# A change to a kernel

A Trainium2 kernel in raw Bass. Each change is traced through the code before it is run; then its result is given, and at the end why.

## The inputs

From the reference program:

~~~python
D_MODEL = 1024
BATCH = 1
SEQ = 512
DEPTH = 2
DEC_BATCH = 8
DEC_SEQ = 1
PAST_LEN = 2048
PAGE_SIZE = 128
N_META = 16
N_MIXERS = 2
N_ATTN_LAYERS = (DEPTH + 1) // 2
N_SSD_LAYERS = DEPTH // 2
N_HEADS = 16
HEAD_DIM = D_MODEL // N_HEADS
N_KV_HEADS = 4
N_IDX_HEADS = 8
IDX_DIM = 64
TOPK_MAX = 256
Q_BLOCK = 128
Q_DIM = N_HEADS * HEAD_DIM
KV_DIM = N_KV_HEADS * HEAD_DIM
QI_DIM = N_IDX_HEADS * IDX_DIM
ATTN_IN_DIM = Q_DIM + 2 * KV_DIM + QI_DIM + IDX_DIM + N_IDX_HEADS
D_INNER = 2 * D_MODEL
SSD_HEAD_DIM = 64
SSD_HEADS = D_INNER // SSD_HEAD_DIM
SSD_GROUPS = 4
HEADS_PER_GROUP = SSD_HEADS // SSD_GROUPS
D_STATE = 128
CONV_W = 4
CONV_DIM = D_INNER + 2 * SSD_GROUPS * D_STATE
SSD_IN_DIM = D_INNER + CONV_DIM + SSD_HEADS
CHUNK = 128
FFN_HIDDEN = 2816
EPS = 1e-6
kernel_name = 'dsa_ssd_macaron_meta_hybrid_step'
~~~

The reference program's inputs, by name, type and shape:

~~~text
x_prompt: float32 [1, 512, 1024]
x_sample: float32 [8, 1, 1024]
cache_k: float32 [1, 161, 128, 4, 64]
cache_v: float32 [1, 161, 128, 4, 64]
cache_kidx: float32 [1, 161, 128, 64]
page_table: int32 [8, 16]
state_ssm: float32 [1, 8, 32, 64, 128]
state_conv: float32 [1, 8, 3, 3072]
meta_tokens: float32 [16, 1024]
norm_ffn_a: float32 [2, 1024]
w_ffn_a_in: float32 [2, 1024, 5632]
w_ffn_a_out: float32 [2, 2816, 1024]
norm_mix: float32 [2, 1024]
norm_ffn_b: float32 [2, 1024]
w_ffn_b_in: float32 [2, 1024, 5632]
w_ffn_b_out: float32 [2, 2816, 1024]
w_attn_in: float32 [1, 1024, 2120]
q_norm: float32 [1, 64]
k_norm: float32 [1, 64]
kidx_norm: float32 [1, 64]
w_attn_out: float32 [1, 1024, 1024]
w_ssd_in: float32 [1, 1024, 5152]
conv_w: float32 [1, 4, 3072]
conv_b: float32 [1, 3072]
dt_bias: float32 [1, 32]
a_log: float32 [1, 32]
d_skip: float32 [1, 32]
gate_norm: float32 [1, 2048]
w_ssd_out: float32 [1, 2048, 1024]
~~~

## The kernel

This version passes the check below. Parts that the changes do not touch are left out, as marked.

~~~python
from contextlib import ExitStack
import numpy as np
import concourse.bass as bass
from concourse import mybir
F32 = mybir.dt.float32
F32R = mybir.dt.float32r
BF16 = mybir.dt.bfloat16
I32 = mybir.dt.int32
U32 = mybir.dt.uint32
ALU = mybir.AluOpType
ACT = mybir.ActivationFunctionType
AX = mybir.AxisListType
ds = bass.ds
P = 128
D = 1024
DT = D // P
META, SEQ, S = 16, 512, 8
T = META + SEQ
N = T + S
H = N // 2
# ... lines 21 to 23 left out
NH, NKV, REP, HD = 16, 4, 4, 64
NIH = 8
# ... lines 26 to 29 left out
NPG = PAST // PAGE
TOPK_P, TOPK_S = 128, 256
NORMED = [K0, K0 + 1] + list(range(QT))
PICK = 2 * (len(NORMED) - 1)
HROWS = 2 * len(NORMED)
# ... lines 35 to 39 left out
BIG = 1e30
GONE = -3e38
# ... lines 42 to 49 left out
    for g, kt in enumerate(GROUPS):
# ... lines 51 to 65 left out
class Chain:
    def __init__(self, eng, sem):
        self.eng, self.sem, self.n, self.at = eng, sem, 0, 0
    def link(self, ins):
        ins.then_inc(self.sem, 1)
        self.n += 1
        self.eng.wait_ge(self.sem, self.n + self.at)
    def mark(self, ins):
        ins.then_inc(self.sem, 1)
        self.n += 1
        return self.n
    def after(self, n):
        self.eng.wait_ge(self.sem, n)
# ... lines 79 to 85 left out
def build(nc, I, O, upto=99):
# ... lines 87 to 91 left out
    acc = ctx.enter_context(nc.psum_tensor("acc", [P, 8, 512], F32))
# ... lines 93 to 95 left out
    scr = sb("scr", [P, 4, N])
    silu_a, hid = scr[:, 0:2], scr[:, 2:4]
    sq, ssum, rstd = sb("sq", [P, N]), sb("ssum", [P, N]), sb("rstd", [P, N])
    gains = sb("gains", [P, 6, DT])
    ones = sb("ones", [P, P])
    epsc = sb("epsc", [P, 1])
# ... lines 102 to 126 left out
    bias = sb("bias", [P, 4, T], F32, core_ctx)
# ... lines 128 to 133 left out
    headsquare = sp3[:].rearrange("p a n -> p (a n)")[:, 0:5 * N].rearrange("p (a n) -> p a n", a=5)
    sraw = scr[:, 2:4, 0:4 * P]
# ... lines 136 to 164 left out
    top8 = sb("top8", [P, NIH], F32, att_ctx)
    scs = sb("scs", [P, S, NPG + 1], F32, att_ctx)
    keys, kmask = sb("keys", [P, S, NPG + 1], I32, att_ctx), sb("kmask", [P, S, NPG + 1], I32, att_ctx)
    khi, klo = sb("khi", [P, S, NPG + 1], F32, att_ctx), sb("klo", [P, S, NPG + 1], F32, att_ctx)
    rank = sb("rank", [P, S, NPG + 1], F32, att_ctx)
    tie_b = sb("tie_b", [P, S], BF16, att_ctx)
    cnt_b = sb("cnt_b", [P, S], BF16, att_ctx)
    cand, step = sb("cand", [P, S], F32, att_ctx), sb("step", [P, S], F32, att_ctx)
# ... lines 173 to 178 left out
    hit = kmask[:].bitcast(F32)
# ... lines 180 to 212 left out
    def halves(ap):
        return ap.rearrange("p (h n) -> p h n", h=2)
# ... lines 215 to 220 left out
    def chunks(eng, count, body, chain=None, per=0):
# ... lines 222 to 236 left out
        base, count = BASE[section], COUNT[section]
        def load(i, u, wait=True):
# ... lines 239 to 291 left out
        base, count = BASE[section], COUNT[section]
# ... lines 293 to 300 left out
        base, count = BASE[section], COUNT[section]
# ... lines 302 to 306 left out
        count = COUNT[section] - (0 if ahead else 1)
# ... lines 308 to 343 left out
        base, count = BASE[section], COUNT[section]
# ... lines 345 to 354 left out
        base, count = BASE[section], COUNT[section]
# ... lines 356 to 376 left out
    def dve_normed_out(dve, chain, section, dst, k, count, first=0, tiles=2):
# ... lines 378 to 405 left out
    def pool_sumsq(pool, chain, k, section, tiles=1):
        for t in range(DT):
# ... lines 408 to 413 left out
            ins = nc.gpsimd.tensor_tensor(ssum[:], ssum[:], sq[:], ALU.add)
# ... lines 415 to 427 left out
        base, gb, count = BASE[f"in{f}{g}"], GBASE[f, g], COUNT[f"in{f}{g}"]
# ... lines 429 to 475 left out
        count = COUNT[section] if count is None else count
# ... lines 477 to 510 left out
    pool_loaded = [sem("pool_loaded0"), sem("pool_loaded1")]
    kv_used = sem("kv_used")
# ... lines 513 to 515 left out
    ki_sq, ki_sum, ki_ready = sem("ki_sq"), sem("ki_sum"), sem("ki_ready")
    tile_done, tile_read, own_read = sem("tile_done"), sem("tile_read"), sem("own_read")
    hw_turned, hw_copied = sem("hw_turned"), sem("hw_copied")
    v_turned, v_copied, att_made = sem("v_turned"), sem("v_copied"), sem("att_made")
    dots_done, relu_done, wsum_done = sem("dots_done"), sem("relu_done"), sem("wsum_done")
    sdots_done, sdots_read = sem("sdots_done"), sem("sdots_read")
    count_asked, count_done = sem("count_asked"), sem("count_done")
    sscore_done, sscore_copied = sem("sscore_done"), sem("sscore_copied")
    sside = sem("sside")
    sraw_done, sraw_ready = sem("sraw_done"), sem("sraw_ready")
# ... lines 526 to 536 left out
    dve_side = sem("dve_side")
# ... lines 538 to 541 left out
    spread = bias[:].rearrange("p a n -> p (a n)")[0:HROWS, 0:HROWS * HD]
    QTILES = [(j, META + (j - 1) * P, META + j * P) for j in range(1, 5)]
    PACKS = [(j, a) for j, _, _ in QTILES for a in range(2)]
    PAIRS = [(j, a, r) for j, a in PACKS for r in range(REP)]
    VBLOCKS = [(c, META + c * P, P) for c in range(4)] + [(4, 0, META)]
# ... lines 547 to 553 stand in the diff
        return ap[:, 0:w].rearrange("p (a n) -> p a n", a=2 if w > 512 else 1)
    def half_rows(b):
# ... lines 556 to 565 left out
    def sp_keys(sp, pair):
        for q in range(2):
            s = 2 * pair + q
            sp.wait_ge(kv_used, s + 1)
# ... lines 570 to 587 left out
    def pe_attention_in(pe):
# ... lines 589 to 608 left out
        def tile(p, t, beside=None):
            n = ATT_IN + p
            if t == 0:
                pe.wait_ge(wl_ready, n + 1)
                pe.wait_ge(tile_read, p - 3) if p > 3 else pe.wait_ge(epilogue_done, ATT_IN + 2 + CREDIT)
            elif p > 3:
                pe.wait_ge(epilogue_done, n + CREDIT)
            for kt in range(DT):
                mm = products(n, kt, t, 4 + 2 * t)
                if kt == DT - 1:
                    mm.then_inc(chunk_done if t else tile_done, 1)
                if beside:
                    beside(kt)
# ... lines 622 to 631 left out
        def turn_weights():
            pe.wait_ge(ki_sq, 2)
            for c, first, m in VBLOCKS:
                first, m = (first, m) if c < 4 else (T, S)
                nc.tensor.transpose(acc[0:m, 3, c * NIH:(c + 1) * NIH], hT[HD:HD + NIH, KI0, first:first + m],
                                    ident[HD:HD + NIH, HD:HD + NIH])
            nc.tensor.matmul(acc[:, 3, 64:96], swap[:], hT[:, QI0:QI0 + QIT, T:N], start=True, stop=True).then_inc(hw_turned, 1)
        def dots(j, i):
            _, q0, w = QTILES[j - 1]
            v = (j - 1) * NIH + i
            half, slot = (i % 2) * HD, v % 2
            if v >= 16:
                pe.wait_ge(relu_done, max(v - 1, 2 * NIH) + SBANKS)
            elif v >= 2:
                pe.wait_ge(relu_done, v - 1)
            else:
# ... lines 648 to 655 stand in the diff
                                      kid[half:half + HD, b * (w // parts):(b + 1) * (w // parts)], start=True, stop=True)
            mm.then_inc(dots_done, 1)
        def cached_dots(kt):
            if kt == 0:
                pe.wait_ge(kic_loaded, 16 * S * NPG)
                pe.wait_ge(hw_copied, 3)
                pe.wait_ge(relu_done, 2 * NIH)
            if kt >= SBANKS:
                return
# ... lines 665 to 674 stand in the diff
            if kt == 4:
                pe.wait_ge(relu_done, 2 * NIH + SBANKS)
            for g in range(4 * (kt - 4), 4 * (kt - 3)):
                mm = nc.tensor.matmul(acc[:, 1, g * S:(g + 1) * S], srelu[:, g::NPG], wz, start=True, stop=True)
            if kt == DT - 1:
                mm.then_inc(sdots_done, 1)
        def own_dots():
            for s in range(S):
# ... lines 683 to 701 stand in the diff
        block(1, 2)
# ... lines 703 to 709 left out
        tile(4, 0, lambda kt: dots(1, kt))
        tile(4, 1, lambda kt: dots(2, kt))
        tile(5, 0, cached_dots)
        tile(5, 1, weighted_dots)
# ... lines 714 to 730 stand in the diff
                                      start=(t == 0), stop=(t == 1), tile_position=(0, 32 * q))
        mm.then_inc(kv_used, 1)
    def pe_attention(pe):
# ... lines 734 to 738 left out
                                      start=True, stop=True)
# ... lines 740 to 748 stand in the diff
        def own_scores():
            for s in range(S):
                for t in range(2):
# ... lines 752 to 779 stand in the diff
                mm = nc.tensor.matmul(acc[:, (n % 2) * 2 + h, 0:H], spread[:, n * P:(n + 1) * P], rstd[0:HROWS, h * H:(h + 1) * H],
# ... lines 781 to 793 left out
        def count(n):
            pe.wait_ge(count_asked, n + 1)
            nc.tensor.matmul(acc[:, 7, 0:S], ones_b[:], cnt_b[:], start=True, stop=True).then_inc(count_done, 1)
# ... lines 797 to 806 left out
                                      p0T[:, a, half_rows(b)], start=True, stop=True)
# ... lines 808 to 826 stand in the diff
                pe.wait_ge(sside, 1)
                nc.tensor.transpose(acc[:, 7, P:2 * P], smax[:], ident[:]).then_inc(sscore_done, 1)
            if step == 2:
                pe.wait_ge(sside, 2)
                nc.tensor.matmul(acc[:, 7, 2 * P:3 * P], ones[:], sdiag[:], start=True, stop=True).then_inc(sscore_done, 1)
            if step == 3:
                pe.wait_ge(sside, 3)
                nc.tensor.matmul(acc[:, 7, 3 * P:4 * P], ones[:], smax[:], start=True, stop=True).then_inc(sscore_done, 1)
# ... lines 835 to 902 left out
            mm.then_inc(r_done, 1)
        def sample_values(s):
            if s:
                pe.wait_ge(spart_ready, s)
            pe.wait_ge(pool_loaded[s % 2], 16 * (NPG // 2 * (S // 2) + s // 2 + 1))
            for i in range(4):
                for q in range(4):
                    r = 4 * q + i
                    mm = nc.tensor.matmul(acc[32 * q:32 * q + 32, 7, 0:256], Ss[:, s, r:r + 2].rearrange("p g h -> p (g h)"),
                                          kv[:, s % 2, r * 256:(r + 1) * 256], start=(i == 0), stop=(i == 3 and q > 0),
                                          tile_position=(0, 32 * q))
            mm.then_inc(kv_used, 1)
            nc.tensor.matmul(acc[0:NH, 7, 0:256], Ss[0:1, s, NPG], vnew[0:1, s], start=False, stop=True).then_inc(spart_done, 1)
        def join_values(s):
            pe.wait_ge(spart_ready, s + 1)
            for t in range(2):
                mm = nc.tensor.matmul(acc[:, 7, 256 + t * 64 + s * 8:256 + t * 64 + s * 8 + 8], spart[:, t * P:(t + 1) * P],
                                      sel[:, 8 * t:8 * t + 8], start=True, stop=True)
            mm.then_inc(spv_done, 1)
        pe.wait_ge(att_made, 4)
        pe.wait_ge(sscore_copied, S + 1)
        for n in range(len(PAIRS) + 5):
            if n < len(PAIRS):
# ... lines 926 to 936 stand in the diff
                    meta_pv(n // 4 - 1)
            if n >= 6 and n % 4 == 2:
# ... lines 939 to 950 stand in the diff
        def relus(j):
            w = QTILES[j - 1][2]
            for i in range(NIH):
                v = (j - 1) * NIH + i
                act.wait_ge(dots_done, v + 1)
                if v >= 2:
                    act.wait_ge(wsum_done, v - 1)
                nc.scalar.activation(flat(neg_s[:, v % 2], w), wide(acc[:, (v % 2) * 2:(v % 2) * 2 + 2], w),
                                     ACT.Relu).then_inc(relu_done, 1)
        rounded(1)
# ... lines 961 to 964 left out
        nc.scalar.activation(scr[0:HD, 0], hT[0:HD, KI0], ACT.Square).then_inc(ki_sq, 1)
        rounded(4)
        act.wait_ge(ki_sum, 1)
        nc.scalar.activation(halves(scr[:, 1]), acc[:, 2:4, 0:H], ACT.Sqrt, bias=epsc[:, 0:1], scale=1.0 / HD).then_inc(ki_sq, 1)
        rounded(5)
        relus(1)
        relus(2)
        rounded(6)
        for b in range(SBANKS):
# ... lines 974 to 1024 stand in the diff
        act.wait_ge(att_made, 2)
        act.wait_ge(sraw_done, 1)
        nc.scalar.copy(Ss[0:1, :, NPG, :], acc[0:1, 0, 0:S * NH].rearrange("p (s h) -> p s h", s=S)).then_inc(sscore_copied, 1)
        def expo(u):
# ... lines 1029 to 1033 left out
            nc.scalar.activation(sp3[:, u % 6, 0:w], sp3[:, u % 6, 0:w], ACT.Exp, bias=rowmin[:, pos:pos + 1],
# ... lines 1035 to 1043 left out
        def out_copy(k):
# ... lines 1045 to 1047 left out
            nc.scalar.copy(hT[:, 4 * a:4 * a + 4, q0:q0 + P], acc[:, 4, :].rearrange("p (r m) -> p r m", r=REP)).then_inc(o_copied, 1)
        def scale_copy(k):
            act.wait_ge(rt_done, k + 1)
            nc.scalar.copy(rT[:, k % 2], acc[32:32 + 2 * REP, 5, 0:P]).then_inc(rt_ready, 1)
        for n in range(len(PAIRS) + 5):
# ... lines 1053 to 1058 left out
                meta_copy(n // 4 - 1)
            if n >= 5 and n % 4 == 1:
# ... lines 1061 to 1071 stand in the diff
                nc.scalar.copy(spart[:], acc[:, 7, 0:256]).then_inc(spart_ready, 1)
        act.wait_ge(so_ready, 4)
# ... lines 1074 to 1076 left out
    def dve_attention(dve, chain):
        def rest(p):
            dve_rest(dve, ATT_IN, 0, p)
        def out(p, t):
# ... lines 1081 to 1085 left out
            bank = (4 if p > 2 else n % 2 * 4) + 2 * t
            last = t == 1 or p == 2
            nc.vector.tensor_tensor(halves(hT[:, 2 * IN_ORDER[p] + t]), acc[:, bank:bank + 2, 0:H], halves(rstd[:]), ALU.mult
# ... lines 1089 to 1096 stand in the diff
                v = (j - 1) * NIH + i
                wt = wtok[:, j - 1, i:i + 1]
                dve.wait_ge(relu_done, v + 1 + (SBANKS if v >= 2 * NIH else 0))
                if i == 0:
                    ins = nc.vector.tensor_scalar(row, neg_s[:, v % 2, 0:w], wt, None, ALU.mult)
                else:
# ... lines 1103 to 1108 stand in the diff
            return chain.mark(nc.vector.max(top8[:], score_row(j)))
        def take_away(j, found):
            chain.after(found)
            return chain.mark(nc.vector.match_replace(score_row(j), top8[:], score_row(j), GONE))
        def rounds(j, first, last):
            for r in range(first, last):
                chain.after(take_away(j, largest(j)))
        def picked(j):
            _, q0, w = QTILES[j - 1]
            row = bias[:, j - 1, 0:w]
            chain.link(nc.vector.tensor_scalar(row, score_row(j), GONE / 1.5, -BIG, ALU.is_gt, ALU.mult))
            if j == 1:
                nc.vector.tensor_tensor(row[:, q0:w], row[:, q0:w], negm[:], ALU.add).then_inc(dve_side, 1)
        def index_keys():
            dve.wait_ge(ki_sq, 2)
# ... lines 1124 to 1126 left out
        def head_weights():
# ... lines 1128 to 1132 left out
            for e in range(2):
                ins = nc.vector.tensor_tensor(wsel.rearrange("p (u z) -> p u z", z=32)[:, :, e * NIH:(e + 1) * NIH],
# ... lines 1135 to 1146 left out
        def own_product():
            dve.wait_ge(sdots_done, SBANKS + 1)
            for e in range(2):
                dots = acc[0:1, 2 * e, 0:32].rearrange("p (s h) -> p s h", h=NIH)
                ins = nc.vector.scalar_tensor_tensor(
# ... lines 1152 to 1169 left out
        def sample_queries():
            dve.wait_ge(ki_sq, 4)
            chain.link(nc.vector.reciprocal(qroot, qroot))
            for t in range(2):
                for half in range(2):
                    rows = half_rows(half)
                    ins = nc.vector.scalar_tensor_tensor(
                        qz[rows, :, t, 8 * t + 4 * half:8 * t + 4 * half + 4], hT[rows, 4 * t:4 * t + 4, T:N].rearrange("p r s -> p s r"),
                        headg[rows, 0:1], qroot[rows].rearrange("p (r s) -> p s r", s=S)[:, :, 4 * t:4 * t + 4], ALU.mult, ALU.mult)
                    ins.then_inc(ki_ready if t and half else dve_side, 1)
# ... lines 1180 to 1191 left out
        nc.vector.tensor_reduce(sel[:], ident[:].rearrange("p (q h) -> p h q", q=4), AX.X, ALU.add).then_inc(dve_side, 1)
        nc.vector.tensor_reduce(in_block[:], ident[:].rearrange("p (i m) -> p i m", m=META), AX.X, ALU.add).then_inc(dve_side, 1)
# ... lines 1194 to 1198 left out
        rest(4)
# ... lines 1200 to 1203 left out
        rest(5)
        dve.wait_ge(hw_turned, 2)
        nc.vector.tensor_copy(wib[0:1].rearrange("p (u e) h -> p u e h", e=2),
                              acc[0:1, 3, P:2 * P].rearrange("p (u z) -> p u z", z=32)[:, :, 0:2 * NIH].rearrange(
                                  "p u (e h) -> p u e h", e=2)).then_inc(dve_side, 1)
# ... lines 1209 to 1236 stand in the diff
        nc.vector.tensor_copy(rep16[:].rearrange("p (i m) -> p i m", m=META),
                              ident[0:META, 0:META].unsqueeze(1).broadcast_to([META, 2 * REP, META])).then_inc(dve_side, 1)
        nc.vector.memset(Ss[:, :, NPG, :], -BIG).then_inc(att_made, 1)
        nc.vector.tensor_copy(spread8.rearrange("p (i d) -> p i d", d=HD),
                              ident[32:32 + 2 * REP, 32:32 + 2 * REP].unsqueeze(2).broadcast_to([2 * REP, 2 * REP, HD])
                              ).then_inc(dve_side, 1)
        dve.wait_ge(v_turned, 1)
        nc.vector.tensor_copy(vnew[0:1].rearrange("p s c -> p (s c)").rearrange("p (b c) -> p b c", b=4), acc[0:1, 4:8, :]
                              ).then_inc(v_copied, 1)
# ... lines 1246 to 1252 stand in the diff
            dve.wait_ge(headspread, n + 1)
            t = NORMED[n]
# ... lines 1255 to 1265 stand in the diff
        dve.wait_ge(first_asked, 1)
        nc.vector.tensor_copy(mask0[:], acc[:, 3, 0:META]).then_inc(dve_side, 1)
        groups = acc[:, 3, 256:512].rearrange("p (a b d) -> p a b d", a=2, b=2)
        inb = in_block[:].rearrange("p (r b) -> p r b", b=2)
        for a in range(2):
            ins = nc.vector.tensor_tensor(vpad[a], groups[:, a].unsqueeze(1).broadcast_to([P, REP, 2, HD]),
                                          inb.unsqueeze(3).broadcast_to([P, REP, 2, HD]), ALU.mult)
            ins.then_inc(att_made if a else dve_side, 1)
        dve.wait_ge(att_made, 4)
        s0 = acc[:, 2, 0:2 * META].rearrange("p (a m) -> p a m", a=2)
        chain.link(nc.vector.scalar_tensor_tensor(neg0[:], s0, -QSCALE, mask0[:].unsqueeze(1).broadcast_to([P, 2, META]),
                                                  ALU.mult, ALU.subtract))
        chain.link(nc.vector.tensor_reduce(min0[:], neg0[:], AX.X, ALU.min))
        nc.vector.tensor_tensor(neg0[:], neg0[:], min0[:].unsqueeze(2).broadcast_to([P, 2, META]), ALU.subtract
# ... lines 1280 to 1321 stand in the diff
            chain.link(nc.vector.tensor_tensor(gt[:], khi[:], over_groups(cand[:]), ALU.is_gt))
            with nc.allow_low_precision(reason="counts up to 17 are exact in bfloat16"):
                nc.vector.tensor_reduce(cnt_b[:], gt[:], AX.X, ALU.add).then_inc(count_asked, 1)
            chain.link(nc.vector.tensor_tensor(rank[:], khi[:], over_groups(cand[:]), ALU.is_equal))
            with nc.allow_low_precision(reason="counts up to 16 are exact in bfloat16"):
                nc.vector.tensor_reduce(tie_b[:], rank[:, :, 0:NPG], AX.X, ALU.add).then_inc(count_asked, 1)
            chain.link(nc.vector.memset(khi[:, :, 0], 0.0))
# ... lines 1329 to 1335 stand in the diff
            chain.link(nc.vector.tensor_scalar(khi[:, :, NPG], acc[:, 7, 32:32 + S], 1.0, None, ALU.mult))
            chain.link(nc.vector.tensor_tensor(khi[:], khi[:], over_groups(step[:]), ALU.is_lt))
            chain.link(nc.vector.tensor_tensor(khi[:], khi[:], rank[:], ALU.mult))
            chain.link(nc.vector.tensor_tensor(khi[:], khi[:], gt[:], ALU.add))
            chain.link(nc.vector.tensor_scalar(khi[:], khi[:], 1.0, BIG, ALU.subtract, ALU.mult))
            dve.wait_ge(sscore_copied, S + 1)
            chain.link(nc.vector.tensor_tensor(Ss[:], Ss[:], khi[:].unsqueeze(3).broadcast_to([P, S, SKEYS, NH]), ALU.add))
            nc.vector.tensor_reduce(smax3, Ss[:].rearrange("p s g h -> p s h g"), AX.X, ALU.max).then_inc(sside, 1)
        def sample_max():
            dve.wait_ge(sscore_done, S + 1)
            chain.link(nc.vector.tensor_reduce(srow[:], acc[:, 7, P:2 * P], AX.X, ALU.max))
            nc.vector.tensor_scalar(sdiag[:], ident[:], srow[:, 0:1], None, ALU.mult).then_inc(sside, 1)
        def sample_less_max():
            dve.wait_ge(sscore_done, S + 2)
            top = acc[:, 7, 2 * P:3 * P].rearrange("p (s h) -> p s h", s=S)
            for s in range(S):
                ins = nc.vector.tensor_tensor(Ss[:, s], Ss[:, s], top[:, s].unsqueeze(1).broadcast_to([P, SKEYS, NH]), ALU.subtract)
                ins.then_inc(sexp_asked, 1)
        def sample_sum():
            dve.wait_ge(sexp_done, 1)
            nc.vector.tensor_reduce(smax3, Ss[:].rearrange("p s g h -> p s h g"), AX.X, ALU.add).then_inc(sside, 1)
# ... lines 1357 to 1363 stand in the diff
            if k >= 2:
                dve.wait_ge(mt_done, k - 1)
            nc.vector.scalar_tensor_tensor(mneg[:, k % 2], acc[:, 6, 0:P].rearrange("p (i m) -> p i m", m=META), -QSCALE,
                                           bias[:, j - 1, 0:META].unsqueeze(1).broadcast_to([P, 2 * REP, META]),
                                           ALU.mult, ALU.subtract).then_inc(mneg_ready, 1)
            dve.wait_ge(mneg_ready, k + 1)
            chain.link(nc.vector.tensor_reduce(mmin[:, k % 2], mneg[:, k % 2], AX.X, ALU.min))
# ... lines 1371 to 1408 left out
        for n in range(len(PAIRS) + 5):
            if n < len(PAIRS):
                if n % 4 == 0:
                    meta_masked(n // 4)
                masked(2 * n)
# ... lines 1414 to 1422 stand in the diff
                scale_out(n // 4 - 2)
            if n in SAMPLE_STEPS:
                SAMPLE_STEPS[n]()
# ... lines 1426 to 1432 left out
    def pool_attention(pool):
        pool_keys_values(pool)
        for t in range(QT):
            pool.wait_ge(at_xh, t + 1)
            nc.gpsimd.tensor_tensor(xl[:, t], hT[:, t], xh[:, t].bitcast(F32), ALU.subtract).then_inc(at_xl, 1)
# ... lines 1438 to 1700 left out
    def act_ssd(act):
# ... lines 1702 to 1707 left out
        def conv_silu(i, u):
            for t in range(2):
                tile = ds(i * 2 + (2 * u + t), 1)
                nc.scalar.activation(xbc[:, tile, 0:T].rearrange("p a n -> p (a n)"), conv[:, t], ACT.Silu,
                                     bias=convb[:, tile]).then_inc(conv_used, 1)
# ... lines 1713 to 1808 left out
    def dve_ssd(dve, chain):
# ... lines 1810 to 1878 left out
        def over_state(s, hf, a, src, ready):
            for g in (2 * hf, 2 * hf + 1):
                h4 = hp[:, hf, g % 2 * GAIN:(g % 2 + 1) * GAIN]
                ins = nc.vector.tensor_tensor(h4, acc[:, 6 - 2 * (s % 2) + a, g * P:(g + 1) * P].unsqueeze(1).broadcast_to([P, GAIN, P]),
# ... lines 1883 to 1909 left out
        both = acc[:, 4, 0:XT * 2 * S].rearrange("p (t s) -> p t s", s=2 * S)
# ... lines 1911 to 1961 left out
        def unit_back(k):
            c, g, m, cols, heads = UNITS[k]
            dve.wait_ge(y_done, k + 1)
            for t in range(GAIN):
                n = g * GAIN + t
                xx = xbc[:, n, cols]
                ins = nc.vector.scalar_tensor_tensor(xx, xx, featp[:, 0, n:n + 1], acc[:, YBANK, t * P:t * P + m], ALU.mult, ALU.add)
# ... lines 1969 to 1999 left out
    def pool_ssd(pool, chain):
        def rest(n):
            slot = n % 2
            pool.wait_ge(wh_ready, n + 1)
            nc.gpsimd.tensor_tensor(wl[:, slot], raw[:, slot], wh[:, slot].bitcast(F32), ALU.subtract).then_inc(wl_ready, 1)
# ... lines 2005 to 2181 left out
        chain = Chain(dve, dve_chain)
# ... lines 2183 to 2213 left out
        chain = Chain(pool, pool_chain)
# ... lines 2215 to 2262 left out
def lay_out_attention(a, L):
    heads = a["w_attn_in"][0]
    q = heads[:, :D].reshape(D, 2, 2, REP, HD).transpose(0, 1, 3, 2, 4).reshape(D, D)
    rest = heads[:, D:]
# ... lines 2267 to 2312 left out
def kernel(**inputs):
# ... lines 2314 to 2317 left out
    ins = {k[3:]: nc.dram_tensor(k, v.shape, mybir.dt.from_np(v.dtype), kind="ExternalInput").ap() for k, v in arrays.items()}
# ... lines 2319 to 2322 left out
~~~

## The check

Each version is built for the chip and then run in the instruction-level simulator with its race detector on. The run must end, and the outputs must be finite and agree with the reference within bounds. A version can fail by a data race, a semaphore race, a deadlock, NaN or inf, wrong values, a read of memory that it has not written, or a refusal by the build. The simulator fills memory that was never written with NaN and refuses most reads of bytes that still belong to an earlier tile.

## Change 1, to the kernel above

~~~diff
--- before.py
+++ after.py
@@ -547,7 +547,10 @@
     QSCALE = HD ** -0.5
     SKEYS = NPG + 1
     SBANKS = NPG * PAGE // (4 * P)
-    EARLY = 2
+    BEFORE = 12
+    STEPS = 32
+    SIDE = (STEPS - BEFORE) // 2
+    VALUES = SIDE + 8
     def wide(ap, w):
         return ap[:, 0:2, 0:w // 2] if w > 512 else ap[:, 0:1, 0:w]
     def flat(ap, w):
@@ -648,8 +651,6 @@
                 pe.wait_ge(ki_ready, 1)
             if v == 16:
                 pe.wait_ge(own_read, 2)
-            if v == 25:
-                pe.wait_ge(ki_sq, 4)
             parts = 2 if w > 512 else 1
             for b in range(parts):
                 mm = nc.tensor.matmul(acc[:, slot * 2 + b, 0:w // parts], hT[half:half + HD, QI0 + i // 2, q0:q0 + P],
@@ -665,10 +666,7 @@
             for u in range(S // 2):
                 mm = nc.tensor.matmul(acc[32 * u:32 * u + 32, kt, :], qs[:, u], kicf[:, u, kt * 4 * P:(kt + 1) * 4 * P],
                                       start=True, stop=True, tile_position=(0, 32 * u))
-            if kt == SBANKS - 1:
-                mm.then_inc(kv_used, 2)
-            else:
-                mm.then_inc(sdots_done, 1)
+            mm.then_inc(kv_used if kt == SBANKS - 1 else sdots_done, 1)
         def weighted_dots(kt):
             if kt < 4:
                 return
@@ -683,19 +681,22 @@
                 half = (s % 2) * HD
                 mm = nc.tensor.matmul(acc[0:1, 2 * (s % 2), s // 2 * NIH:(s // 2 + 1) * NIH], kid[half:half + HD, T + s:T + s + 1],
                                       qs[half:half + HD, s // 2, s % 2 * NIH:(s % 2 + 1) * NIH], start=True, stop=True)
+                if s == S - 2:
+                    mm.then_inc(kv_used, 1)
             mm.then_inc(sdots_done, 1)
-        def sample_squares(kt):
-            if kt == DT - 1:
+        def sample_queries(kt):
+            if kt == 2:
                 pe.wait_ge(ki_sq, 3)
+                pe.wait_ge(relu_done, 4 * NIH + SBANKS)
                 for half in range(2):
                     mm = nc.tensor.matmul(acc[half_rows(half), 3, 0:QT * S], ones[half_rows(half), 0:HD], qsq[half_rows(half)],
                                           start=True, stop=True)
                 mm.then_inc(ki_sum, 1)
-        def first_scores(s, kt):
-            if kt == 3:
-                if s == 0:
-                    pe.wait_ge(ki_ready, 2)
-                    pe.wait_ge(relu_done, 4 * NIH + SBANKS)
+            if kt == 6:
+                pe.wait_ge(ki_ready, 2)
+                pe_raw_scores(pe, 0)
+        def scores(s, kt):
+            if kt == 4:
                 pe_raw_scores(pe, s)
         block(0, 2)
         pe.wait_ge(std_ready, norm + 1)
@@ -714,17 +715,19 @@
         own_dots()
         tile(6, 0)
         tile(6, 1, lambda kt: dots(3, kt))
-        tile(7, 0, sample_squares)
-        tile(7, 1, lambda kt: dots(4, kt))
-        tile(8, 0, lambda kt: first_scores(0, kt))
-        tile(8, 1, lambda kt: first_scores(1, kt))
+        tile(7, 0, lambda kt: dots(4, kt))
+        tile(7, 1, sample_queries)
+        tile(8, 0, lambda kt: scores(1, kt))
+        tile(8, 1, lambda kt: scores(2, kt))
     def pe_raw_scores(pe, s):
-        if s >= EARLY + 2:
+        if s in (2, 3, 6, 7):
             pe.wait_ge(sraw_ready, s - 1)
+        if s == 4:
+            pe.wait_ge(v_copied, 3)
         pe.wait_ge(sp_keys_loaded[s % 2], 16 * NPG // 2 * (s // 2 + 1))
         pe.wait_ge(pool_loaded[s % 2], 16 * NPG // 2 * (s // 2 + 1))
         keys_of = kv[:, s % 2].rearrange("p (l j t) -> p t j l", l=P, t=2)
-        bank = (0 if s < EARLY else 4) + s % 2
+        bank = s // 4 * 4 + s % 2
         for t in range(2):
             for q in range(4):
                 mm = nc.tensor.matmul(acc[32 * q:32 * q + 32, bank, :], qz[:, s, t, :], keys_of[:, t, 4 * q:4 * q + 4],
@@ -740,9 +743,11 @@
         mm.then_inc(v_turned, 1)
         def turn_scores(s):
             pe.wait_ge(sraw_ready, s + 1)
-            if s > EARLY:
+            if s:
                 pe.wait_ge(sscore_copied, s)
-            bank = 2 + s if s < EARLY else 6
+            if s == 2:
+                pe.wait_ge(v_copied, 3)
+            bank = 7 if s < 2 else 6
             for j in range(4):
                 mm = nc.tensor.transpose(acc[:, bank, j * P:(j + 1) * P], sraw[:, s % 2, j * P:(j + 1) * P], ident[:])
             mm.then_inc(sscore_done, 1)
@@ -752,28 +757,32 @@
                     mm = nc.tensor.matmul(acc[0:1, 0, s * NH + t * 8:s * NH + t * 8 + 8], hT[:, K0 + t, T + s:T + s + 1],
                                           qz[:, s, t, 8 * t:8 * t + 8], start=True, stop=True)
             mm.then_inc(sraw_done, 1)
-        turn_scores(0)
-        turn_scores(1)
+        pe_raw_scores(pe, 3)
         pe.wait_ge(v_copied, 1)
         for c, first, m in VBLOCKS:
             for t in range(VT2):
                 mm = nc.tensor.transpose(acc[0:m, 4 + c // 2, (c % 2) * 256 + t * P:(c % 2) * 256 + (t + 1) * P],
                                          hT[:, V0 + t, first:first + m], ident[:])
         mm.then_inc(v_turned, 1)
+        turn_scores(0)
         for n, t in enumerate(NORMED):
             pe.wait_ge(headsq, n + 1)
             w = pick[:, PICK - 2 * n:PICK - 2 * n + HROWS]
             for h in range(2):
-                mm = nc.tensor.matmul(acc[0:HROWS, h, 0:H], w, headsquare[:, n % 5, h * H:(h + 1) * H],
+                mm = nc.tensor.matmul(acc[0:HROWS, 2 + h, 0:H], w, headsquare[:, n % 5, h * H:(h + 1) * H],
                                       start=(n == 0), stop=(n == len(NORMED) - 1))
             mm.then_inc(headsum, 1)
         pe.wait_ge(att_made, 1)
+        turn_scores(1)
+        turn_scores(2)
         pe.wait_ge(headread, 1)
-        pe.wait_ge(sscore_copied, EARLY)
-        pe.wait_ge(v_copied, 3)
+        pe.wait_ge(sraw_ready, 4)
         for n in SPREADS:
-            if n in (4, 8):
-                pe_raw_scores(pe, EARLY + n // 8)
+            if n == 4:
+                turn_scores(3)
+                pe_raw_scores(pe, 4)
+            if n == 8:
+                pe_raw_scores(pe, 5)
             if n >= 2:
                 pe.wait_ge(headread, n)
             for h in range(2):
@@ -808,19 +817,23 @@
         mm.then_inc(first_asked, 1)
         count(2)
         pe.wait_ge(first_ready, 5)
-        for n in range(3, 32):
-            s = EARLY + (n - 3) // 4
-            if n % 4 == 3 and s < S:
-                turn_scores(s)
-            if n % 4 == 1 and s + 2 < S:
-                pe_raw_scores(pe, s + 2)
-                if s + 3 == S:
-                    own_scores()
+        for n in range(3, BEFORE):
+            if n == 3:
+                turn_scores(4)
+            if n == 5:
+                pe_raw_scores(pe, 6)
+            if n == 7:
+                turn_scores(5)
+            if n == 10:
+                pe_raw_scores(pe, 7)
+                own_scores()
             count(n)
+        turn_scores(6)
+        turn_scores(7)
         def sample_steps(step):
             if step == 0:
-                count(32)
-                pe.wait_ge(count_asked, 34)
+                count(STEPS)
+                pe.wait_ge(count_asked, STEPS + 2)
                 nc.tensor.matmul(acc[:, 7, 16:16 + S], before_b[:], tie_b[:], start=True, stop=True)
                 nc.tensor.matmul(acc[:, 7, 32:32 + S], ones_b[:], tie_b[:], start=True, stop=True).then_inc(count_done, 1)
             if step == 1:
@@ -926,11 +939,15 @@
                 if n % 4 == 0:
                     meta_qk(n // 4)
                 qk(n)
+            if n and BEFORE + 2 * n - 1 < STEPS:
+                count(BEFORE + 2 * n - 1)
             if 1 <= n <= len(PAIRS):
                 turn(2 * n - 2)
                 turn(2 * n - 1)
                 if n % 4 == 0:
                     meta_turn(n // 4 - 1)
+            if BEFORE + 2 * n < STEPS:
+                count(BEFORE + 2 * n)
             if 2 <= n <= len(PAIRS) + 1:
                 pv(n - 2)
                 if n % 4 == 1:
@@ -939,12 +956,12 @@
                 turn_scale(n // 4 - 1)
             if n >= 7 and n % 4 == 3:
                 spread_scale(n // 4 - 1)
-            if n % 2 == 1 and n < 8:
-                sample_steps(n // 2)
-            if n >= 8 and (n - 8) % 3 == 0 and (n - 8) // 3 < S:
-                sample_values((n - 8) // 3)
-            if n >= 9 and (n - 9) % 3 == 0 and (n - 9) // 3 < S:
-                join_values((n - 9) // 3)
+            if n % 2 == 1 and SIDE < n < SIDE + 8:
+                sample_steps((n - SIDE) // 2)
+            if n >= VALUES and (n - VALUES) % 2 == 0 and (n - VALUES) // 2 < S:
+                sample_values((n - VALUES) // 2)
+            if n > VALUES and (n - VALUES) % 2 == 1 and (n - VALUES) // 2 < S:
+                join_values((n - VALUES) // 2)
     def act_attention_in(act):
         def rounded(p):
             act_round(act, ATT_IN, 0, p)
@@ -974,51 +991,52 @@
             if b < SBANKS - 1:
                 act.wait_ge(sdots_done, b + 1)
             else:
-                act.wait_ge(kv_used, 2)
+                act.wait_ge(kv_used, 1)
             nc.scalar.activation(srelu[:, b * 4 * P:(b + 1) * 4 * P], acc[:, b, :], ACT.Relu).then_inc(relu_done, 1)
         rounded(7)
         relus(3)
-        rounded(8)
+        relus(4)
         act.wait_ge(epilogue_done, ATT_IN + 7 + CREDIT)
         nc.scalar.activation(qsq.rearrange("p (t s) -> p t s", s=S), hT[:, 0:QT, T:N], ACT.Square).then_inc(ki_sq, 1)
         act.wait_ge(ki_sum, 2)
         nc.scalar.activation(qroot, acc[:, 3, 0:QT * S], ACT.Sqrt, bias=epsc[:, 0:1], scale=1.0 / HD).then_inc(ki_sq, 1)
-        relus(4)
+        rounded(8)
+        act.wait_ge(wsum_done, 4 * NIH)
+        act_raw_copy(act, 0)
         rounded(9)
-        act.wait_ge(wsum_done, 4 * NIH)
-        for s in range(EARLY):
-            act_raw_copy(act, s)
+        act_raw_copy(act, 1)
     def act_raw_copy(act, s):
         act.wait_ge(kv_used, s + 3)
         if s >= 2:
             act.wait_ge(sscore_done, s - 1)
-        nc.scalar.copy(sraw[:, s % 2], acc[:, (0 if s < EARLY else 4) + s % 2, :]).then_inc(sraw_ready, 1)
+        nc.scalar.copy(sraw[:, s % 2], acc[:, s // 4 * 4 + s % 2, :]).then_inc(sraw_ready, 1)
     def act_attention(act):
         act.wait_ge(epilogue_done, BASE["attn_out"] + CREDIT)
         def turned_copy(s):
             act.wait_ge(sscore_done, s + 1)
             nc.scalar.copy(Ss[:, s, 0:NPG, :].rearrange("p (q j) h -> p q j h", q=4),
-                           acc[:, 2 + s if s < EARLY else 6, :].rearrange("p (j q h) -> p q j h", q=4, h=32)[:, :, :, 0:NH]
+                           acc[:, 7 if s < 2 else 6, :].rearrange("p (j q h) -> p q j h", q=4, h=32)[:, :, :, 0:NH]
                            ).then_inc(sscore_copied, 1)
         for n, t in enumerate(NORMED):
             if n >= 5:
                 act.wait_ge(headsum, n - 4)
             if n == 5:
                 turned_copy(0)
-                turned_copy(1)
+                act_raw_copy(act, 2)
             nc.scalar.activation(headsquare[:, n % 5], hT[:, t], ACT.Square).then_inc(headsq, 1)
         act.wait_ge(headsum, len(NORMED))
-        nc.scalar.activation(halves(rstd[0:HROWS]), acc[0:HROWS, 0:2, 0:H], ACT.Sqrt, bias=epsc[0:HROWS, 0:1],
+        nc.scalar.activation(halves(rstd[0:HROWS]), acc[0:HROWS, 2:4, 0:H], ACT.Sqrt, bias=epsc[0:HROWS, 0:1],
                              scale=1.0 / HD).then_inc(headsq, 1)
-        act_raw_copy(act, EARLY)
-        act_raw_copy(act, EARLY + 1)
+        for s in range(1, 4):
+            turned_copy(s)
+            act_raw_copy(act, s + 2)
         act.wait_ge(first_ready, 1)
         nc.scalar.activation(neg0[:], neg0[:], ACT.Exp, scale=-1.0).then_inc(first_done, 1)
         act.wait_ge(first_asked, 2)
         nc.scalar.copy(p0T[:].rearrange("p a m -> p (a m)"), acc[0:META, 2, 0:2 * P]).then_inc(first_ready, 1)
         act.wait_ge(first_asked, 3)
         nc.scalar.copy(hT[:, 0:QT, 0:META], acc[:, 3, 0:P].rearrange("p (t m) -> p t m", t=QT)).then_inc(first_ready, 1)
-        for s in range(EARLY, S):
+        for s in range(4, S):
             turned_copy(s)
             if s + 2 < S:
                 act_raw_copy(act, s + 2)
@@ -1061,11 +1079,11 @@
                 out_copy(n // 4 - 1)
             if n >= 6 and n % 4 == 2:
                 scale_copy(n // 4 - 1)
-            if n == 5:
+            if n == SIDE + 5:
                 act.wait_ge(sexp_asked, S)
                 nc.scalar.activation(Ss[:], Ss[:], ACT.Exp, scale=QSCALE).then_inc(sexp_done, 1)
-            if n >= 8 and (n - 8) % 3 == 0 and (n - 8) // 3 < S:
-                s = (n - 8) // 3
+            if n >= VALUES and (n - VALUES) % 2 == 0 and (n - VALUES) // 2 < S:
+                s = (n - VALUES) // 2
                 act.wait_ge(spart_done, s + 1)
                 if s:
                     act.wait_ge(spv_done, s)
@@ -1089,8 +1107,8 @@
                                     ).then_inc(epilogue_done if last else tile_read if p > 2 else dve_side, 1)
         def score_row(j):
             w = QTILES[j - 1][2]
-            return scr[:, j - 3, 0:w] if j > 2 else (sq, ssum)[j - 1][:, 0:w]
-        def weighted(j):
+            return (sq, ssum, scr[:, 0], scr[:, 1])[j - 1][:, 0:w]
+        def weighted(j, between=None):
             _, q0, w = QTILES[j - 1]
             row = score_row(j)
             for i in range(NIH):
@@ -1103,6 +1121,8 @@
                     dve.wait_ge(wsum_done, v)
                     ins = nc.vector.scalar_tensor_tensor(row, neg_s[:, v % 2, 0:w], wt, row, ALU.mult, ALU.add)
                 ins.then_inc(wsum_done, 1)
+                if between:
+                    between(i)
             dve.wait_ge(wsum_done, j * NIH)
             chain.link(nc.vector.tensor_tensor(row[:, q0:w], row[:, q0:w], negm[:], ALU.add))
         def largest(j):
@@ -1209,28 +1229,31 @@
         nc.vector.tensor_copy(wz, acc[:, 3, 2 * P:2 * P + S]).then_inc(hw_copied, 1)
         weighted(1)
         out(4, 0)
-        weighted(2)
+        weighted(2, lambda i: rounds(1, i, i + 1))
         out(4, 1)
         rest(6)
+        rounds(1, 8, 16)
         out(5, 0)
-        rounds(1, 0, 6)
+        rounds(2, 0, 8)
         out(5, 1)
         cached_scores()
         own_product()
         rest(7)
         sample_keys()
+        rounds(2, 8, 11)
         out(6, 0)
-        weighted(3)
+        weighted(3, lambda i: rounds(2, 11 + i, min(12 + i, 16)))
         out(6, 1)
-        rest(8)
+        weighted(4, lambda i: rounds(3, i, i + 1))
         out(7, 0)
         sample_queries()
-        weighted(4)
+        rest(8)
+        rounds(3, 8, 10)
         out(7, 1)
         rest(9)
-        rounds(1, 6, 10)
+        rounds(3, 10, 13)
         out(8, 0)
-        rounds(1, 10, 16)
+        rounds(3, 13, 16)
         out(8, 1)
         nc.vector.tensor_copy(spread.rearrange("p (h d) -> p h d", d=HD),
                               ident[0:HROWS, 0:HROWS].unsqueeze(2).broadcast_to([HROWS, HROWS, HD])).then_inc(att_made, 1)
@@ -1246,7 +1269,7 @@
         dve.wait_ge(v_turned, 2)
         nc.vector.tensor_copy(vtok[:, 0:4], acc[:, 4:6, :].rearrange("p b (j c) -> p (b j) c", j=2)).then_inc(v_copied, 1)
         nc.vector.tensor_copy(vtok[0:META, 4], acc[0:META, 6, 0:256]).then_inc(v_copied, 1)
-        rounds(2, 0, 8)
+        chain.link(nc.vector.tensor_copy(bias[:, 3], score_row(4)))
         dve.wait_ge(headsq, len(NORMED) + 1)
         nc.vector.reciprocal(rstd[0:HROWS], rstd[0:HROWS]).then_inc(headread, 1)
         for n in SPREADS:
@@ -1255,11 +1278,9 @@
             x = halves(hT[:, t])
             nc.vector.scalar_tensor_tensor(x, x, headg[:, 1:2] if t >= K0 else headg[:, 0:1],
                                            acc[:, (n % 2) * 2:(n % 2) * 2 + 2, 0:H], ALU.mult, ALU.mult).then_inc(headread, 1)
-            if n < 8:
-                rounds(2, 8 + n, 9 + n)
         dve.wait_ge(headread, len(SPREADS) + 1)
         nc.vector.tensor_copy(q0s.rearrange("p (t m) -> p t m", m=META), hT[:, 0:QT, 0:META]).then_inc(att_made, 1)
-        for j in range(1, 3):
+        for j in range(1, 4):
             picked(j)
         dve.wait_ge(sdots_read, 1)
         chain.link(nc.vector.memset(cand[:], 2.0 ** 15))
@@ -1280,42 +1301,38 @@
                                 ).then_inc(first_ready, 1)
         def over_groups(ap):
             return ap.unsqueeze(2).broadcast_to([P, S, SKEYS])
-        chosen = taken = None
-        for n in range(32):
+        row4 = bias[:, 3]
+        def ask(n):
+            with nc.allow_low_precision(reason="counts up to 17 are exact in bfloat16"):
+                chain.link(nc.vector.tensor_tensor(hit, khi[:], over_groups(cand[:]), ALU.is_ge))
+                nc.vector.tensor_reduce(cnt_b[:], hit, AX.X, ALU.add).then_inc(count_asked, 1)
+        def answer(n):
             b = 15 - n % 16
-            j = 3 + n // (TOPK_P // 8)
-            if taken:
-                chain.after(taken)
-            found = largest(j)
+            dve.wait_ge(count_done, n + 1)
+            chain.link(nc.vector.tensor_scalar(step[:], acc[:, 7, 0:S], TOPK_S - 0.5, 2.0 ** b, ALU.is_ge, ALU.mult))
+            chain.link(nc.vector.scalar_tensor_tensor(
+                cand[:], step[:], -(2.0 ** (b - 1)) if b else -1.0, cand[:], ALU.add, ALU.add))
+            if n == 15:
+                chain.link(nc.vector.tensor_tensor(hit, khi[:], over_groups(cand[:]), ALU.subtract))
+                chain.link(nc.vector.tensor_scalar(hit, hit, -1.0, 1.0, ALU.max, ALU.min))
+                chain.link(nc.vector.scalar_tensor_tensor(khi[:], hit, 65536.0, klo[:], ALU.mult, ALU.add))
+                chain.link(nc.vector.memset(cand[:], 2.0 ** 15))
+        def last_round(n):
+            if n < TOPK_P // 8:
+                chain.link(nc.vector.max(top8[:], row4))
+                chain.link(nc.vector.match_replace(row4, top8[:], row4, GONE))
+            if n == TOPK_P // 8 - 1:
+                chain.link(nc.vector.tensor_scalar(row4, row4, GONE / 1.5, -BIG, ALU.is_gt, ALU.mult))
+        for n in range(BEFORE):
+            ask(n)
             if n == 1:
                 dve.wait_ge(first_done, 1)
                 chain.link(nc.vector.tensor_reduce(sum0[:], neg0[:], AX.X, ALU.add))
                 chain.link(nc.vector.reciprocal(sum0[:], sum0[:]))
                 nc.vector.tensor_tensor(neg0[:], neg0[:], sum0[:].unsqueeze(2).broadcast_to([P, 2, META]), ALU.mult
                                         ).then_inc(first_ready, 2)
-            if chosen:
-                chain.after(chosen)
-            hits = chain.mark(nc.vector.tensor_tensor(hit, khi[:], over_groups(cand[:]), ALU.is_ge))
-            chain.after(hits)
-            with nc.allow_low_precision(reason="counts up to 17 are exact in bfloat16"):
-                nc.vector.tensor_reduce(cnt_b[:], hit, AX.X, ALU.add).then_inc(count_asked, 1)
-            taken = take_away(j, found)
-            dve.wait_ge(count_done, n + 1)
-            stepped = chain.mark(nc.vector.tensor_scalar(step[:], acc[:, 7, 0:S], TOPK_S - 0.5, 2.0 ** b, ALU.is_ge, ALU.mult))
-            chain.after(stepped)
-            chosen = chain.mark(nc.vector.scalar_tensor_tensor(
-                cand[:], step[:], -(2.0 ** (b - 1)) if b else -1.0, cand[:], ALU.add, ALU.add))
-            if n == 15:
-                chain.after(chosen)
-                chain.link(nc.vector.tensor_tensor(hit, khi[:], over_groups(cand[:]), ALU.subtract))
-                chain.link(nc.vector.tensor_scalar(hit, hit, -1.0, 1.0, ALU.max, ALU.min))
-                nc.vector.scalar_tensor_tensor(khi[:], hit, 65536.0, klo[:], ALU.mult, ALU.add).then_inc(dve_side, 1)
-                chosen = chain.mark(nc.vector.memset(cand[:], 2.0 ** 15))
-            if n in (15, 31):
-                chain.after(taken)
-                picked(j)
-                taken = None
-        chain.after(chosen)
+            last_round(n)
+            answer(n)
         smax3 = smax[:].rearrange("p (s h) -> p s h", s=S)
         gt = klo
         def sample_threshold():
@@ -1329,7 +1346,7 @@
             for g in range(NPG):
                 chain.link(nc.vector.tensor_tensor(khi[:, :, g + 1], khi[:, :, g], rank[:, :, g], ALU.add))
         def sample_mask():
-            dve.wait_ge(count_done, 34)
+            dve.wait_ge(count_done, STEPS + 2)
             chain.link(nc.vector.tensor_scalar(step[:], acc[:, 7, 0:S], -1.0, float(TOPK_S), ALU.mult, ALU.add))
             chain.link(nc.vector.tensor_tensor(khi[:, :, 0:NPG], khi[:, :, 0:NPG], acc[:, 7, 16:16 + S].unsqueeze(2).broadcast_to(
                 [P, S, NPG]), ALU.add))
@@ -1357,7 +1374,8 @@
         def sample_scale():
             dve.wait_ge(sscore_done, S + 3)
             nc.vector.reciprocal(srinv[:].rearrange("p s h -> p (s h)"), acc[:, 7, 3 * P:4 * P]).then_inc(sside, 1)
-        SAMPLE_STEPS = {0: sample_threshold, 1: sample_mask, 3: sample_max, 4: sample_less_max, 6: sample_sum, 7: sample_scale}
+        SAMPLE_STEPS = {SIDE + n: step_of for n, step_of in ((0, sample_threshold), (1, sample_mask), (3, sample_max),
+                                                            (4, sample_less_max), (6, sample_sum), (7, sample_scale))}
         def meta_masked(k):
             j, a = PACKS[k]
             dve.wait_ge(mqk_done, 2 * k + 2)
@@ -1414,9 +1432,19 @@
                 masked(2 * n + 1)
                 if n % 4 == 3:
                     meta_less_min(n // 4)
+            m = BEFORE + 2 * n
+            if n and m - 1 < STEPS:
+                answer(m - 1)
+            if m < STEPS:
+                ask(m)
+                last_round(m)
             if 1 <= n <= len(PAIRS):
                 copy_turned(2 * n - 2)
                 copy_turned(2 * n - 1)
+            if m < STEPS:
+                answer(m)
+                ask(m + 1)
+                last_round(m + 1)
             if n >= 5 and n % 4 == 1:
                 total(n // 4 - 1)
             if n >= 8 and n % 4 == 0:
~~~

### Trace

1. Hunks in order.
- Constants: BEFORE=12, STEPS=32, SIDE=10, VALUES=18 replace EARLY.
- `dots`: the `ki_sq` wait at v=25 goes.
- `cached_dots`: `kv_used` +1 instead of +2; `own_dots` adds +1 at s=6.
- Query squares (bank 3) and raw scores 0 move into tile (7,1); raw 1 and 2 into tile 8.
- `pe_raw_scores`: bank is `s // 4 * 4 + s % 2`.
- `pe_attention`: raw 3 early, turns in bank 7 then 6, head sums in banks 2-3, raw 4 and 5 among SPREADS.
- Counts 0-11 precede the pair loop, 12-31 run inside it; sample work shifts to n=11..33.
- ScalarE: `relus(4)` before `rounded(8)`, copies reordered.
- VectorE: top-k rounds spread out; row 4 copied to `bias[:, 3]`; `ask`/`answer`/`last_round`.

2. Can `kv_used` release something early? The last cached matmul gives 1, the s=6 matmul in `own_dots` gives 2, raw score s gives s+3. All increments come from TensorE, whose matmuls complete in program order. ScalarE's `wait_ge(kv_used, 1)` needs only the last cached matmul. `sp_keys` needs 1 and 2 for its first pair, both after the last cached read. The total is still 10 after raw 7.

3. Bank 3 lost its guard at v=25. The squares now run at kt=2 of tile (7,1), after `dots(4)` was issued, and `wait_ge(relu_done, 4 * NIH + SBANKS)` =36 means all 32 relus and 4 cached ones have been read. The next writer of bank 3 is the head sum, issued after `ki_ready` 2; VectorE gives that after waiting `ki_sq` 4, the Sqrt that reads bank 3. Covered.

4. Does that 36 form a cycle? ScalarE needs `dots_done` 32 and `wsum_done` 30. VectorE's `weighted(4)` follows `out(6, 1)`, which needs tile (6,1) only. ScalarE then needs epilogue 7, given by `out(6, 1)`, and `ki_sum` 2. VectorE runs `out(7, 0)` (tile (7,0) complete), `sample_queries`, then `rest(8)`, for which ScalarE's `rounded(8)` follows `ki_sq` 4. Tile (8,0) needs `rest(8)` and `tile_read` 5 from `out(7, 0)`. No cycle on the printed lines.

5. Might `qsq` or `qroot` share bytes with what `weighted(4)` touches? Both are views whose definitions are left out. Formerly `weighted(4)` came after `sample_queries`; now it comes before, so a view inside `scr[:, 1]` or `neg_s` would lose ordering. The old code let `relus(4)` write `neg_s` while `sample_queries` read `qroot`, so `qroot` at least is not in `neg_s`. The rest is unseen and remains a risk, not a finding.

6. Raw scores 0-3 use banks 0,1,0,1. Raw 2 waits `sraw_ready` 1, raw 3 waits 2. `act_raw_copy(act, 0)` now precedes `rounded(9)` and needs `kv_used` 3 and `wsum_done` 32, both already reachable. Copy 1 needs `kv_used` 4 from tile (8,0). The key load for s=2 waits `kv_used` 3, met by raw 0; its place on the SP queue is left out.

7. Turns. Turn 0 writes bank 7 after `v_copied` 1, which covers the `vnew` read of banks 4-7; V transposes use banks 4, 5, 6 only. Turn 1 waits `sscore_copied` 1. Turn 2 writes bank 6 after `v_copied` 3. The first count writes bank 7 after turn 2 has waited `sscore_copied` 2, hence after both bank-7 copies.

8. `sraw` slots: copy 2 (slot 0) waits `sscore_done` 1; copy 3 waits 2; copy 4 waits 3; copy 5 waits 4. ScalarE order after the head Sqrt: turned 1, raw 3, turned 2, raw 4, turned 3, raw 5. TensorE order: turn 1, turn 2, `sraw_ready` 4, then n=4: turn 3 (needs `sscore_copied` 3 = turned 2, before raw copy 4) and raw 4; n=8: raw 5. It advances. SPREADS n=0 rewrites banks 0-1 after `sraw_ready` 4, and n=1 rewrites banks 2-3 after `headread` 1, which follows the Sqrt of banks 2:4.

9. Counts 3-11: turn 4 needs `sscore_copied` 4; raw 6 (bank 4) needs `sraw_ready` 5; turn 5 needs `sraw_ready` 6; raw 7 (bank 5) needs 6; turns 6 and 7 need 7 and 8. ScalarE's s=1..3 and s=4..7 loops supply these. Own scores use bank 0, idle after the spreads.

10. Row 4: is `bias[:, 3]` clear of `spread`? HROWS=20, so `spread` covers elements 0..1279; row 3 starts at 3*528=1584. Disjoint. `picked(3)` writes elements from 1056 only after `headread` len(SPREADS)+1. Row 4 gets 16 rounds at counts 0..15, the last at n=1; its first reader is pack 6 at n=24.

11. Other rounds: row 1 gets 0-7 and 8-15. Row 2 gets 0-7, 8-10, then 11+i up to 15, with empty ranges for i≥5. Row 3 gets 0-7, 8-9, 10-12, 13-15. Sixteen each. `top8` reuse goes through `chain.after` on each replacement.

12. Pair loop counts. VectorE n=0: ask 12, answer 12, ask 13. n=1: answer 13, ask 14, copies, answer 14, ask 15. n=9: answer 29, ask 30, answer 30, ask 31. n=10: answer 31, then `sample_threshold` raises `count_asked` to 34. TensorE n=1: count 13 before the turns, count 14 after; n=10: count 31. At n=1 VectorE reaches ask 14 before its copies and answer 14 after them, matching turns then count 14. `cnt_b` is rewritten only after `count_done` for the prior count.

13. At n=1 of the first loop `ask(1)` now precedes `wait_ge(first_done, 1)`. That wait depends on ScalarE's exponential after `first_ready` 1, already given, so asking earlier cannot block it.

14. Sample steps: TensorE n=11,13,15,17; VectorE n=10,11,13,14,16,17; ScalarE Exp n=15. VectorE at n=14 waits for step 2 at TensorE n=15. Before it come `qk(15)`, turns 28-29, `pv(13)` and the scale spread. VectorE has finished masks 28-29 and copies 26-27 by then, and ScalarE's scale copy at n=14 rests on the n=13 total. It moves, as far as printed waits tell.

15. Values: TensorE and ScalarE n=18,20..32, joins n=19..33, inside 0..36. `sample_values(s)` waits `spart_ready` s; ScalarE waits `spv_done` s, from the join at the previous odd n. `sample_values(0)` writes bank 7 columns 0:256 and the joins 256:384; `sample_scale` reads 384:512, disjoint. The Trainium skill states `first_mm` clears bits, not data, so those columns survive.

16. Weighing: no printed line gives a race, cycle or wrong count. The riskiest new printed access is the spread write to banks 0-1 over raw scores 2 and 3, closed by `pe.wait_ge(sraw_ready, 4)`. The remaining doubt is the unseen placement of `qsq` and `qroot` and of the key loads on SP. The forecast is a pass.

Verdict before the run: it passes the check (chance of passing: 77 in 100).

### Result

The version failed with a data race.

~~~text
PsumBankConflict: PSUM bank conflict (core 0): PE WRITE(acc) and the earlier DVE READ(acc) both use PSUM bank 7, partitions 0-31, and nothing orders them: the earlier instruction is DVE instruction #714 and engine PE is only synchronized with DVE instructions through #713.
Prior Instruction I-5782 : DVE Reciprocal wait:S[sscore_done]>=11 out=[dt.float32@kmask_set:[[136, 128], [1, 128]]] in=[dt.float32@acc_set+3968:[[4096, 128], [1, 128]]]  update:S[sside]++1
Current Instruction I-11640 :  PE Matmult wait:S[pool_loaded0]>=528 out=[dt.float32@acc_set+3584:[[4096, 32], [1, 256]]] in=[dt.float32@kic_set:[[8192, 128], [1, 256]], dt.float32@Ss_set:[[2176, 128], [1, 32]]] start_tensor_calc=True stop_tensor_calc=False tile_size=(128, 32) tile_position=(0, 0) 
~~~

## Trying a fix

The message pairs VectorE instruction #714, the Reciprocal in `sample_scale`, with the first matmul of `sample_values(0)`. The read starts at 3968, bank 7 column 384; the write starts at 3584, bank 7 column 0. Step 15 calls them disjoint, but a bank conflict goes by bank and partitions, not columns. VectorE issues the read at n=17; TensorE issues the write at n=18. With s=0 the function skips `spart_ready` and waits only for `pool_loaded`, so TensorE is known to be past #713 only. The new `VALUES = SIDE + 8` moved this pair from n=7 and 8; likely left-out waits at the old place ordered it. A repair can make TensorE wait for the Reciprocal's own increment, the fourth of `sside`. Placed in `sample_values(0)`, that wait covers all later values and joins without shifting the schedule.

~~~diff
--- before.py
+++ after.py
@@ -916,4 +916,6 @@
             mm.then_inc(r_done, 1)
         def sample_values(s):
+            if s == 0:
+                pe.wait_ge(sside, 4)
             if s:
                 pe.wait_ge(spart_ready, s)
~~~

The four printed increments of `sside` are the mask maximum, `sdiag`, the sum and the Reciprocal, so 4 means that bank 7 has been read. The Reciprocal needs `sscore_done` 11, which TensorE gives at n=17, before the new wait at n=18, so no cycle appears. Later writes follow in TensorE order. The risk is a left-out increment of `sside`, or a second conflict in the denser values steps that this stop hid. A pass is the likelier outcome. Chance of passing: 82 in 100.

The patched version passed the check.

The run confirms that a wait for the reciprocal's own increment, `sside` 4, orders the bank 7 write, and that it brings neither a deadlock nor a second fault in the simulator; the patched version was not run on a chip. The patch cures the fault and keeps the whole change. That left-out waits ordered the old place is a guess, marked "likely" in the try.

## Why change 1 failed

The deciding rule is the PSUM page's in the Trainium skill: PSUM is guarded by bank and quadrant, so a TensorE write and a VectorE read at once in one of them raise `PSUM_COLLISION` even at disjoint columns, and the reader mostly gets wrong data. A chip could be harmed. The printed lines of the old version show no direct wait for the reciprocal either, and they do not identify the wait that ordered the pair there.

The trace in hindsight. Step 15 reached the exact pair and closed it with disjoint columns and with `first_mm`, which clears bits, not data. Both facts are true. Surviving data answers a different question from whether two engines may use the bank at once.

Counting `sside` would have shown the gap. The printed TensorE waits stopped at 3, and `sample_values(0)` had no wait on VectorE until the patched version gave it one.

Step 14 listed `sample_scale` at VectorE n=17 but never set it against TensorE n=18, and checked progress more than order. Step 16 then said that no printed line gives a race, although the printed waits leave this pair unordered. The recounted figures elsewhere hold: 1280 against 1584 elements, sixteen rounds per row, values at n=18 to 32.

To carry over. When a change re-times steps that share a PSUM bank and quadrant, find for each pair of accesses by two different engines a wait, direct or through a chain of other waits, that starts the later access only after the earlier one has completed. Disjoint columns do not replace that wait, nor does a gap of one loop trip.
